# Hybrid block: gated FFNs, mLSTM and HGRN mixer, cross-attention, norms

A Trainium2 kernel in Tile, and a series of changes to it. Each change is traced through the code, then its result is given.

The kernel holds the 256 rows of x in SBUF and runs a gated FFN, an mLSTM/HGRN mixer, cross-attention and a second FFN over them. Each weight unit is loaded into `wraw`, and each of its two pieces is split into a high part in `whi` and a low part in `wlo`, so that three matmuls per product accumulate in two `acc` tiles in PSUM. `run` walks `steps` and issues loads and splits ahead of the piece being multiplied, while `tick` and `flush` emit timed functions and background entries from `bg`. Operands and intermediates share the 22 slots of tag `s4`, scratch uses `s2` and `small`, and TensorE transposes and small products use the four banks of `tr`. The framework derives all semaphores from the tile accesses in code order, and a tile's slot is released after its last access.

## The inputs

The reference program's inputs, by name, type and shape:

~~~text
x: float32 [1, 256, 2048]
mem: float32 [1, 256, 2048]
norm_ffn1: float32 [1, 2048]
ffn1_w1: float32 [1, 2048, 5632]
ffn1_w3: float32 [1, 2048, 5632]
ffn1_w2: float32 [1, 5632, 2048]
norm_mix: float32 [1, 2048]
w_in: float32 [1, 2048, 11272]
mlstm_conv_w: float32 [1, 4, 1024]
mlstm_conv_b: float32 [1, 1024]
mlstm_ig_bias: float32 [1, 4]
mlstm_fg_bias: float32 [1, 4]
mlstm_head_norm: float32 [1, 1024]
hgrn_lb_logits: float32 [2, 1024]
hgrn_head_norm: float32 [1, 1024]
w_proj_m: float32 [1, 1024, 2048]
w_proj_h: float32 [1, 1024, 2048]
w_out: float32 [1, 2048, 2048]
norm_xattn: float32 [1, 2048]
norm_mem: float32 [1, 2048]
xattn_wq: float32 [1, 2048, 2048]
xattn_wkv: float32 [1, 2048, 4096]
xattn_wo: float32 [1, 2048, 2048]
norm_ffn2: float32 [1, 2048]
ffn2_w1: float32 [1, 2048, 5632]
ffn2_w3: float32 [1, 2048, 5632]
ffn2_w2: float32 [1, 5632, 2048]
norm_final: float32 [2048]
~~~

## The kernel

This version passes the check below. Parts that the changes do not touch are left out, as marked.

~~~python
from collections import deque
from contextlib import ExitStack
import numpy as np
import concourse.bacc as bacc
import concourse.bass as bass
import concourse.tile as tile
from concourse import mybir
from concourse._compat import with_exitstack
from concourse.bass_utils import run_bass_kernel_spmd
F32 = mybir.dt.float32
F32R = mybir.dt.float32r
AF = mybir.ActivationFunctionType
ALU = mybir.AluOpType
AX = mybir.AxisListType
PSUM = bass.MemoryType.PSUM
P = 128
T = 256
D = 2048
DFF = 5632
EPS = 1e-6
NEG = -1.0e30
LEVELS = (1, 2, 4, 8, 16, 32, 64)
QK_SCALE = 128 ** -0.5
C_ID, C_ONE, C_LE, C_GT, C_M0, C_M1, C_LV = 0, 128, 256, 384, 512, 641, 898
C_END = C_LV + 64 * len(LEVELS)
ROWS = [
    ("norm_ffn1", 16), ("norm_mix", 16), ("norm_xattn", 16), ("norm_mem", 16), ("norm_ffn2", 16),
    ("mlstm_head_norm", 8), ("hgrn_head_norm", 8), ("hgrn_lb_logits", 16),
    ("mlstm_conv_b", 8),
    ("mlstm_conv_w", 32),
# ... lines 31 to 43 left out
        right = np.flatnonzero((s[0] // l) % 2 == 1)
        c[:, C_LV + i * 64:C_LV + (i + 1) * 64] = (same & ((r // l) % 2 == 0))[:, right]
    return c
class Sub:
    def __init__(self, unit, index, mm):
        self.unit, self.index, self.mm = unit, index, mm
        self.hi = self.lo = None
class Unit:
    def __init__(self, wap, row0, nk, n0, n, nsub):
        self.wap, self.row0, self.nk, self.n0, self.n, self.nsub = wap, row0, nk, n0, n, nsub
        self.raw = None
class Block:
    SPLIT_AHEAD = 3
    LOAD_AHEAD = 9
    def __init__(self, ctx, tc, a, out):
        self.tc, self.nc, self.a, self.out = tc, tc.nc, a, out
        pool = lambda name, bufs, **kw: ctx.enter_context(tc.tile_pool(name=name, bufs=bufs, **kw))
        self.const = pool("const", 1)
        self.xp = pool("xp", 1)
        self.wraw = pool("wraw", 5)
        self.whi = pool("whi", 4)
        self.wlo = pool("wlo", 4)
        self.s4 = pool("s4", 22)
        self.s2 = pool("s2", 4)
        self.small = pool("small", 4)
        self.acc = pool("acc", 4, space=PSUM)
        self.tr = pool("tr", 4, space=PSUM)
        self.steps = []
        self.now = 0
        self.timed = []
        self.bg = deque()
        self.uid = 0
    def nm(self, s):
        self.uid += 1
        return f"{s}_{self.uid}"
    def t4(self, shape, dtype=F32, name="t"):
        return self.s4.tile(shape, dtype, name=self.nm(name), tag="s4")
    def t2(self, shape, dtype=F32, name="t"):
        return self.s2.tile(shape, dtype, name=self.nm(name), tag="s2")
    def sm(self, n, name="sm", tag=None, bufs=None):
        kw = {} if bufs is None else {"bufs": bufs}
        return self.small.tile([P, n], F32, name=self.nm(name), tag=tag or f"sm{n}", **kw)
    def ps(self, shape, name="ps"):
        return self.tr.tile(shape, F32, name=self.nm(name), tag="tr")
    def pacc(self, shape, name="pa"):
        return self.acc.tile(shape, F32, name=self.nm(name), tag="acc")
    def do(self, fn):
        self.steps.append(fn)
    def after(self, ticks, fn):
        self.timed.append((self.now + ticks, fn))
    def tick(self):
        self.now += 1
        due = [f for t, f in self.timed if t <= self.now]
        self.timed = [(t, f) for t, f in self.timed if t > self.now]
        for f in due:
            f()
        if self.bg:
            self.bg.popleft()()
    def flush(self, bg=True):
        while self.timed:
            due, self.timed = self.timed, []
            for _, f in sorted(due, key=lambda x: x[0]):
                f()
        while bg and self.bg:
            self.bg.popleft()()
    def load(self, u, parts=1):
        if u.raw is None:
            u.raw = self.wraw.tile([P, u.nk, u.n], F32, name=self.nm("wr"), tag="wr")
            src = u.wap[u.row0:u.row0 + u.nk * P, u.n0:u.n0 + u.n].rearrange("(k p) n -> p k n", p=P)
            step = u.nk // parts
            for k in range(0, u.nk, step):
                self.nc.sync.dma_start(u.raw[:, k:k + step, :], src[:, k:k + step, :])
    def split(self, s):
        if s.hi is not None:
            return
        u = s.unit
        self.load(u)
        nk = u.nk // u.nsub
        raw = u.raw[:, s.index * nk:(s.index + 1) * nk, :]
        s.hi = self.whi.tile([P, nk, u.n], F32R, name=self.nm("wh"), tag="wh")
        s.lo = self.wlo.tile([P, nk, u.n], F32R, name=self.nm("wl"), tag="wl")
        self.nc.scalar.copy(s.hi, raw)
        self.nc.vector.tensor_sub(s.lo, raw, s.hi.bitcast(F32))
    def run(self):
        subs = [s for s in self.steps if isinstance(s, Sub)]
        i = 0
        for st in self.steps:
            if not isinstance(st, Sub):
                st()
                continue
            for s in subs[i:i + self.LOAD_AHEAD + 1]:
                self.load(s.unit)
            for s in subs[i:i + self.SPLIT_AHEAD + 1]:
                self.split(s)
            st.mm(st.hi, st.lo)
# ... lines 139 to 141 left out
    def gemm_nat(self, ops, wap, n0, n, evac, kts=None, row0=0, late=0):
# ... lines 143 to 146 left out
        def mm_for(k0, nk):
            def mm(hi, lo, ts=(0, 1)):
                if k0 == 0:
                    box["ps"] = [self.pacc([P, n]) for _ in range(2)]
                if k0 >= nkt - 2 * late and len(ts) == 2:
                    ts = (0,)
                    box.setdefault("late", []).append(lambda: mm(hi, lo, (1,)))
                for j in range(nk):
                    kt = k0 + j
                    xh, xl = pairs[kt // 4]
                    for t in ts:
                        sl = slice(t * P, (t + 1) * P)
                        a_h, a_l = xh[:, kt % 4, sl], xl[:, kt % 4, sl]
                        o = box["ps"][t]
                        nc.tensor.matmul(o, a_h, hi[:, j, :], start=(kt == 0), stop=False)
                        nc.tensor.matmul(o, a_h, lo[:, j, :], start=False, stop=False)
                        nc.tensor.matmul(o, a_l, hi[:, j, :], start=False, stop=(kt == nkt - 1))
            return mm
        for k0 in range(0, nkt, 4):
            u = Unit(wap, row0 + k0 * P, 4, n0, n, 2)
            for q in range(2):
                self.steps.append(Sub(u, q, mm_for(k0 + 2 * q, 2)))
        if not late:
            self.do(lambda: evac(box["ps"]))
            return
        def finish():
            evac(box["ps"], (0,))
            for f in box["late"]:
                f()
            evac(box["ps"], (1,))
        self.do(finish)
    def gemm_tr(self, ops, wap, n0, evac):
# ... lines 179 to 181 left out
        def mm_for(k0, nk):
            def mm(hi, lo):
                if k0 == 0:
                    box["ps"] = [self.pacc([P, T]) for _ in range(2)]
                for j in range(nk):
                    kt = k0 + j
                    xh, xl = ops[kt // 4][0][:, kt % 4, :], ops[kt // 4][1][:, kt % 4, :]
                    for c in range(2):
                        sl = slice(c * P, (c + 1) * P)
                        o = box["ps"][c]
                        nc.tensor.matmul(o, hi[:, j, sl], xh, start=(kt == 0), stop=False)
                        nc.tensor.matmul(o, hi[:, j, sl], xl, start=False, stop=False)
                        nc.tensor.matmul(o, lo[:, j, sl], xh, start=False, stop=(kt == nkt - 1))
            return mm
        for k0 in range(0, nkt, 8):
            u = Unit(wap, k0 * P, 8, n0, 256, 2)
            for q in range(2):
                self.steps.append(Sub(u, q, mm_for(k0 + 4 * q, 4)))
        self.do(lambda: evac(box["ps"]))
    def turn(self, src, gain, dst, halves=(0, 1)):
        nc = self.nc
        hi, lo = dst
        for h in halves:
            ps = self.ps([P, 2, T])
            for j in range(2):
                for t in range(2):
                    c = (2 * h + j) * P
                    nc.tensor.transpose(ps[:, j, t * P:(t + 1) * P], src(t)[:, c:c + P], self.ident)
            if gain is None:
                nc.scalar.copy(hi[:, 2 * h:2 * h + 2, :], ps)
                nc.vector.tensor_sub(lo[:, 2 * h:2 * h + 2, :], ps, hi[:, 2 * h:2 * h + 2, :].bitcast(F32))
            else:
                for j in range(2):
                    k = 2 * h + j
                    g = gain[:, k:k + 1]
                    nc.scalar.activation(hi[:, k, :], ps[:, j, :], AF.Copy, scale=g)
                    nc.vector.scalar_tensor_tensor(
                        lo[:, k, :], in0=ps[:, j, :], scalar=g, in1=hi[:, k, :].bitcast(F32),
                        op0=ALU.mult, op1=ALU.subtract)
    def pair(self):
        return (self.t4([P, 4, T], F32R, "oh"), self.t4([P, 4, T], F32R, "ol"))
    def turn_later(self, src, gain, dst, ticks=1):
        self.after(ticks, lambda: self.turn(src, gain, dst, (0,)))
        self.after(ticks + 1, lambda: self.turn(src, gain, dst, (1,)))
    def turn_on_vector(self, src, gain, dst, ticks=1):
        nc = self.nc
        box = {}
        sv = src.rearrange("p t (k j c) -> p t k j c", k=4, j=4)
        def blocks(i):
            if i == 0:
                box["t"] = self.t4([P, 4, T], name="tt")
            dv = box["t"].rearrange("p k (t i c) -> p t k i c", t=2, i=4)
            for j in range(4):
                nc.vector.transpose(dv[32 * j:32 * j + 32, :, :, i, :], sv[32 * i:32 * i + 32, :, :, j, :])
        def parts():
            hi, lo = dst
            tt = box["t"]
            if gain is None:
                nc.scalar.copy(hi, tt)
                nc.vector.tensor_sub(lo, tt, hi.bitcast(F32))
                return
            for k in range(4):
                g = gain[:, k:k + 1]
                nc.scalar.activation(hi[:, k, :], tt[:, k, :], AF.Copy, scale=g)
                nc.vector.scalar_tensor_tensor(lo[:, k, :], in0=tt[:, k, :], scalar=g, in1=hi[:, k, :].bitcast(F32),
                                               op0=ALU.mult, op1=ALU.subtract)
        for i in range(4):
            self.after(ticks + i, lambda i=i: blocks(i))
        self.after(ticks + 4, parts)
    def setup(self):
        nc, a = self.nc, self.a
        c = self.const.tile([P, C_END], F32, name="cst")
# ... lines 254 to 256 left out
        self.m0, self.m1 = sl(C_M0, 129), sl(C_M1, 257)
        self.lv, at = [], C_LV
        for l in LEVELS:
            self.lv.append(sl(at, 64))
            at += 64
        self.mhalf = self.const.tile([P, 8], F32, name="mhalf")
        cols = self.const.tile([P, sum(n for _, n in ROWS)], F32, name="cols")
        self.col, groups, at = {}, [], 0
        for name, n in ROWS:
            if len(groups) < 2 or at + n - groups[-1][0][1] > P:
                groups.append([])
            groups[-1].append((name, at, n))
            self.col[name] = cols[:, at:at + n]
            at += n
        self.stages = []
        def load(group):
            st = self.const.tile([P, P], F32, name=self.nm("stage"))
            first = group[0][1]
            for name, o, n in group:
                src = a[name]
                dims = " ".join("abc"[:len(src.shape)])
                src = src.rearrange(f"{dims} -> ({dims})")
                nc.scalar.dma_start(st[o - first:o - first + n, :], src.rearrange("(k p) -> k p", p=P))
            end = group[-1][1] + group[-1][2]
            def turn():
                ps = self.ps([P, P])
                n = end - first
                nc.tensor.transpose(ps[:, :n], st[:n, :], self.ident[:n, :n])
                nc.vector.tensor_copy(cols[:, first:end], ps[:, :n])
            return turn
        nc.scalar.dma_start(self.ident, a["consts"][:, :P])
        turn_first = load(groups[0])
        nc.vector.memset(self.mhalf, -0.5)
        def rest():
            nc.scalar.dma_start(c[:, P:], a["consts"][:, P:])
            turns = [load(g) for g in groups[1:]]
            self.gbias = self.const.tile([P, 8], F32, name="gbias")
            nc.scalar.dma_start(self.gbias[:, 0:4], a["mlstm_ig_bias"][0].partition_broadcast(P))
            nc.scalar.dma_start(self.gbias[:, 4:8], a["mlstm_fg_bias"][0].partition_broadcast(P))
            def finish():
                for t in turns:
                    t()
                self.lower_bounds()
# ... lines 300 to 302 left out
    def lower_bounds(self):
        nc = self.nc
        l0, l1 = self.col["hgrn_lb_logits"][:, 0:8], self.col["hgrn_lb_logits"][:, 8:16]
        w = self.const.tile([P, 5, 8], F32, name="lbw")
        self.lb = self.const.tile([P, 8], F32, name="lb")
        self.oml = self.const.tile([P, 8], F32, name="oml")
# ... lines 309 to 319 left out
    def load_x(self):
        nc = self.nc
        self.x = [self.xp.tile([P, 2, 512], F32, name=f"x{c}") for c in range(4)]
        units = []
        for st in self.steps:
            if isinstance(st, Sub) and st.unit not in units:
                units.append(st.unit)
            if len(units) == 3:
                break
# ... lines 329 to 337 left out
    def rstd_of(self, ss, n, dim):
        nc = self.nc
        ms = self.sm(n, "ms")
        nc.vector.tensor_scalar(ms, ss, 1.0 / dim, EPS, op0=ALU.mult, op1=ALU.add)
        r = self.sm(n, "rstd", tag=f"rstd{n}")
        nc.gpsimd.tensor_tensor(r, ms, self.mhalf[:, :n], op=ALU.pow)
        return r
    def squares(self, src, ss_col):
        junk = self.t2([P, 512], name="junk")
        self.nc.scalar.activation(junk[:, :src.shape[-1]], src, AF.Square, accum_out=ss_col)
    class Norm:
        pass
    def norm_begin(self, gain):
        n = self.Norm()
        n.ss = self.small.tile([P, 2, 4], F32, name=self.nm("ss"), tag="ss")
        n.gain = None if gain is None else self.col[gain]
        n.ops = [None] * 4
        n.count = 0
        return n
    def norm_chunk(self, n, c, ticks=1):
        if n.gain is not None:
            n.ops[c] = self.pair()
            g = n.gain[:, 4 * c:4 * c + 4]
            if c < 3:
                self.turn_on_vector(self.x[c], g, n.ops[c], ticks)
            else:
                self.turn_later(lambda t: self.x[c][:, t, :], g, n.ops[c], ticks)
        self.squares_of(n, c)
    def squares_of(self, n, c):
        for t in range(2):
            self.squares(self.x[c][:, t, :], n.ss[:, t, c:c + 1])
        n.count += 1
        if n.count == 4:
            s = self.sm(2, "sst")
            self.nc.vector.tensor_reduce(s, n.ss, axis=AX.X, op=ALU.add)
            n.rstd = self.rstd_of(s, 2, D)
# ... lines 374 to 383 left out
    def ffn(self, norm, w1, w3, w2, chunk_done, end=False):
        nc = self.nc
        ops = LazyOps(lambda: norm().ops)
        for f0, f1 in ((0, 6), (6, 11)):
            us = [None] * (f1 - f0)
            for f in range(f0, f1):
                box = {}
                def evac_a(ps, box=box):
                    box["s"] = self.t4([P, 2, 512], name="sil")
                    for t in range(2):
                        nc.scalar.activation(box["s"][:, t, :], ps[t], AF.Silu, scale=norm().rstd[:, t:t + 1])
                def evac_b(ps, box=box, f=f, us=us, f0=f0):
                    s = box["s"]
                    for t in range(2):
                        nc.vector.scalar_tensor_tensor(
                            s[:, t, :], in0=ps[t], scalar=norm().rstd[:, t:t + 1], in1=s[:, t, :],
                            op0=ALU.mult, op1=ALU.mult)
                    us[f - f0] = self.pair()
                    self.turn_on_vector(s, None, us[f - f0])
                self.gemm_nat(ops, w1, f * 512, 512, evac_a)
                self.gemm_nat(ops, w3, f * 512, 512, evac_b)
            for c in range(4):
                last = f1 == 11
                def evac(ps, ts=(0, 1), c=c, last=last):
                    done = (lambda: chunk_done(c, ts)) if end else (lambda: chunk_done(c))
                    self.add_to_x(c, ps, 0.5, done if last else None, ts)
                self.gemm_nat(LazyOps(lambda us=us: us, f1 - f0), w2, c * 512, 512, evac, row0=f0 * 512,
                              late=4 if end and last and c == 3 else 0)
    def row_scale(self, n):
# ... lines 413 to 415 left out
        for t in range(2):
            nc.vector.tensor_scalar(d[:, t, :], self.ident, n.rstd[:, t:t + 1], None, op0=ALU.mult)
            nc.tensor.matmul(ps[:, t * P:(t + 1) * P], self.ones, d[:, t, :], start=True, stop=True)
        self.R = self.const.tile([P, T], F32, name="rowscale")
        nc.vector.tensor_copy(self.R, ps)
    def mixer(self, norm, chunk_done):
# ... lines 422 to 424 left out
        H = [dict(), dict()]
        M = {}
        self.Y = {"h": [None] * 2, "m": [None] * 2}
        def start():
            self.row_scale(norm())
        first = [True]
        def scaled(dst, ps):
            if first[0]:
                start()
                first[0] = False
            nc.vector.tensor_mul(dst, ps, self.R)
        for g in range(4):
            b, hh = g // 2, 2 * (g % 2)
            def evac_f(ps, b=b, hh=hh):
                if hh == 0:
                    H[b]["f"] = self.t4([P, 4, T], name="f")
                for c in range(2):
                    scaled(H[b]["f"][:, hh + c, :], ps[c])
            def evac_q(ps, b=b, hh=hh):
                if hh == 0:
                    H[b]["q"] = self.t4([P, 4, T], name="q")
                for c in range(2):
                    scaled(H[b]["q"][:, hh + c, :], ps[c])
                if hh == 2:
                    self.hgrn_levels(H[b], b)
            self.gemm_tr(ops, w, 4104 + g * 256, evac_f)
            self.gemm_tr(ops, w, 3080 + g * 256, evac_q)
        def nat_evac(box, key, j, func=None, n=512):
            def evac(ps):
                r = norm().rstd
                box[key][j] = self.t4([P, 2, n], name=key)
                for t in range(2):
                    nc.scalar.activation(box[key][j][:, t, :], ps[t], func or AF.Copy, scale=r[:, t:t + 1])
            return evac
        HB = {"v": [None] * 2, "g": [None] * 2}
# ... lines 460 to 464 left out
        MO = [None] * 2
        def evac_o(j):
            def evac(ps):
                r = norm().rstd
                if j == 0:
                    for i in range(2):
                        MO[i] = self.t4([P, 2, 512], name="mo")
                lo = 344 * j
                hi = min(lo + 344, 1024)
# ... lines 474 to 479 left out
                if j == 2:
                    gs = self.small.tile([P, 2, 8], F32, name=self.nm("gs"), tag="gs")
# ... lines 482 to 490 left out
        for key, base in (("q", 0), ("k", 512)):
            for g in range(2):
                def evac_c(ps, key=key, g=g, base=base):
                    if g == 0:
                        M[key] = self.t4([P, 4, T], name="m" + key)
                    for c in range(2):
# ... lines 497 to 500 left out
                        ch = base // P + h
                        self.bg.append(lambda raw=raw, h=h, ch=ch: self.conv(raw, M[key][:, h, :], ch))
                self.gemm_tr(ops, w, base + g * 256, evac_c)
        self.do(lambda: self.bg.extend(self.mlstm_scores(M)))
        MV = {"v": [None] * 2}
# ... lines 506 to 509 left out
        G = {}
        for c in range(4):
            for key, base in (("gm", 7176), ("gh", 9224)):
                def evac_g(ps, key=key):
                    r = norm().rstd
                    G[key] = self.t4([P, 2, 512], name=key)
                    for t in range(2):
                        nc.scalar.activation(G[key][:, t, :], ps[t], AF.Sigmoid, scale=r[:, t:t + 1])
# ... lines 518 to 520 left out
            def evac_m(ps):
                for t in range(2):
                    nc.vector.tensor_mul(G["gm"][:, t, :], ps[t], G["gm"][:, t, :])
            def evac_h(ps, c=c):
                gm, gh = G["gm"], G["gh"]
                for t in range(2):
                    nc.vector.tensor_mul(gh[:, t, :], ps[t], gh[:, t, :])
                    nc.vector.tensor_add(gm[:, t, :], gm[:, t, :], gh[:, t, :])
                merged[c] = self.pair()
                if c < 3:
                    self.turn_on_vector(gm, None, merged[c])
                else:
                    self.turn_later(lambda t: gm[:, t, :], None, merged[c])
# ... lines 534 to 536 left out
            def evac(ps, c=c):
                self.add_to_x(c, ps, 1.0, lambda: chunk_done(c))
            self.gemm_nat(LazyOps(lambda: merged, 4), a["w_out"][0], 512 * c, 512, evac)
    def hgrn_levels(self, h, b):
        nc = self.nc
        S = {}
        flat = lambda t: t.rearrange("p h t -> p (h t)")
        def compact(l):
            S["qt", l] = self.t2([P, 512], name="qt")
            return S["qt", l]
        def prep_f():
            f = h["f"]
            nc.scalar.activation(f, f, AF.Sigmoid)
            for i in range(4):
                hd = 4 * b + i
                nc.vector.tensor_scalar(f[:, i, :], f[:, i, :], self.oml[:, hd:hd + 1], self.lb[:, hd:hd + 1],
                                        op0=ALU.mult, op1=ALU.add)
        def prep_k():
            S["k"] = self.t4([P, 4, T], name="k")
            nc.vector.tensor_scalar(S["k"], h["f"], 1.0, -QK_SCALE, op0=ALU.subtract, op1=ALU.mult)
            nc.scalar.activation(h["q"], h["q"], AF.Silu)
            qt = compact(1)
            nc.vector.tensor_mul(qt.rearrange("p (n l) -> p n l", l=1), halves(h["q"], 1)[1], halves(h["f"], 1)[1])
        def prep_g():
            nc.vector.tensor_scalar_max(h["f"], h["f"], 2.0 ** -60)
# ... lines 562 to 564 left out
            nc.gpsimd.memset(S["suf"], 0.0)
            S["kt"] = self.t4([P, 4, T], name="kt")
            nc.vector.tensor_copy(S["kt"], S["k"])
            S["at"] = self.t4([P, 2, 4, P], name="at")
            h["at"] = S["at"]
        def halves(t, l):
            v = flat(t).rearrange("p (n two l) -> p n two l", two=2, l=l)
            return v[:, :, 0, :], v[:, :, 1, :]
        def diag():
            for j in range(2):
                ps = self.ps([P, 4, P])
                sl = slice(j * P, (j + 1) * P)
                for i in range(4):
                    nc.tensor.matmul(ps[:, i, :], S["k"][:, i, sl], h["q"][:, i, sl], start=True, stop=True)
                nc.vector.tensor_mul(S["at"][:, j], ps, self.ident.unsqueeze(1).broadcast_to([P, 4, P]))
        def pick(i):
            l = LEVELS[i]
            kt, qt = S["k"] if l == 1 else S["kt"], S["qt", l]
            ps = self.ps([P, 2, 4, 64])
            for j in range(2):
                for g in range(4):
                    nc.tensor.matmul(ps[:, j, g, :], kt[:, g, j * P:(j + 1) * P],
                                     qt[:, g * P + j * 64:g * P + j * 64 + 64], start=True, stop=True)
            msk = self.lv[i].bitcast(mybir.dt.int32).rearrange("p (n l) -> p n l", l=l)
            n = 64 // l
            for j in range(2):
                dst = S["at"][:, j].rearrange("p g (n two l) -> p g n two l", two=2, l=l)[:, :, :, 1, :]
                nc.vector.copy_predicated(dst, msk.unsqueeze(1).broadcast_to([P, 4, n, l]),
                                          ps[:, j].rearrange("p g (n l) -> p g n l", l=l))
        def merge(l):
            pl, pr = halves(S["pre"], l)
            sl, _ = halves(S["suf"], l)
            n = 1024 // (2 * l)
            nc.vector.tensor_add(sl, sl, pr[:, :, l - 1:l].broadcast_to([P, n, l]))
            nc.vector.tensor_add(pr, pr, pl[:, :, l - 1:l].broadcast_to([P, n, l]))
        def decay(l):
            _, pr = halves(S["pre"], l)
            sl, _ = halves(S["suf"], l)
            _, qr = halves(h["q"], l)
            kl, _ = halves(S["k"], l)
            qo = compact(l).rearrange("p (n l) -> p n l", l=l)
            ko, _ = halves(S["kt"], l)
            n = 1024 // (2 * l)
            ek = self.t2([P, n, l], name="ek")
# ... lines 609 to 612 left out
        def cross():
            ps = self.ps([P, 4, P])
            for i in range(4):
                nc.tensor.matmul(ps[:, i, :], S["kt"][:, i, 0:P], S["qt", 128][:, i * P:(i + 1) * P], start=True, stop=True)
            h["ax"] = self.small.tile([P, 4, P], F32, name=self.nm("ax"), tag="ax", bufs=2)
            nc.scalar.copy(h["ax"], ps)
        ths = [prep_f, prep_k, prep_g, diag, lambda: pick(0)]
        for i, l in enumerate(LEVELS):
            ths.append(lambda l=l: merge(l))
            ths.append(lambda l=l: decay(2 * l))
            ths.append((lambda i=i: pick(i + 1)) if i + 1 < len(LEVELS) else cross)
        self.bg.extend(ths)
    def hgrn_out(self, h, hb, b):
        nc = self.nc
        def one(t):
            ps = self.ps([P, 4, P])
            for i in range(4):
                v = [hb["v"][b][:, s, i * P:(i + 1) * P] for s in range(2)]
                if t == 0:
                    nc.tensor.matmul(ps[:, i, :], h["at"][:, 0, i, :], v[0], start=True, stop=True)
                else:
                    nc.tensor.matmul(ps[:, i, :], h["ax"][:, i, :], v[0], start=True, stop=False)
                    nc.tensor.matmul(ps[:, i, :], h["at"][:, 1, i, :], v[1], start=False, stop=True)
            sq = self.t2([P, 4, P], name="hsq")
            nc.scalar.activation(sq, ps, AF.Square)
            ss = self.sm(4, "hss")
            nc.vector.tensor_reduce(ss, sq, axis=AX.X, op=ALU.add)
            r = self.rstd_of(ss, 4, 128)
            y = hb["g"][b]
            for i in range(4):
                ys = y[:, t, i * P:(i + 1) * P]
                nc.vector.scalar_tensor_tensor(ys, in0=ps[:, i, :], scalar=r[:, i:i + 1], in1=ys,
                                               op0=ALU.mult, op1=ALU.mult)
        def turn(half):
            if half == 0:
                self.Y["h"][b] = self.pair()
            y = hb["g"][b]
            self.turn(lambda t: y[:, t, :], self.col["hgrn_head_norm"][:, 4 * b:4 * b + 4], self.Y["h"][b], (half,))
        return [lambda: one(0), lambda: one(1), lambda: turn(0), lambda: turn(1)]
    def conv(self, raw, dst, ch):
        nc = self.nc
        cw = self.col["mlstm_conv_w"]
        nc.vector.tensor_scalar(dst, raw[:, 0:T], cw[:, ch:ch + 1], None, op0=ALU.mult)
        for j in range(1, 4):
            nc.vector.scalar_tensor_tensor(dst, in0=raw[:, j:j + T], scalar=cw[:, 8 * j + ch:8 * j + ch + 1],
                                           in1=dst, op0=ALU.mult, op1=ALU.add)
        nc.scalar.activation(dst, dst, AF.Silu, bias=self.col["mlstm_conv_b"][:, ch:ch + 1])
    def mlstm_weights(self, m):
        nc = self.nc
        gs = m["gates"]
        m["mt"] = self.small.tile([P, 4, 2], F32, name="mt", tag="mt", bufs=1)
        m["nmt"] = self.small.tile([P, 4, 2], F32, name="nmt", tag="nmt", bufs=1)
        m["e"] = [None] * 4
        def logs():
            f = gs[:, :, 4:8]
            ab = self.small.tile([P, 2, 4], F32, name="fab", tag="fab", bufs=1)
            lf = self.small.tile([P, 2, 4], F32, name="lf", tag="lf", bufs=1)
# ... lines 670 to 674 left out
        def head(h):
            lf = [m["lf"][:, t, h:h + 1] for t in range(2)]
            ig = [gs[:, t, h:h + 1] for t in range(2)]
            di = self.small.tile([P, P], F32, name=self.nm("di"), tag="di", bufs=1)
            r0 = self.small.tile([P, 129], F32, name=self.nm("r0"), tag="r0", bufs=1)
            r1 = self.small.tile([P, 257], F32, name=self.nm("r1"), tag="r1", bufs=1)
            for t, r, o in ((0, r0, 0), (1, r1, 129)):
                nc.vector.tensor_scalar(di, self.ident, ig[t], None, op0=ALU.mult)
                nc.vector.scalar_tensor_tensor(r[:, o:o + P], in0=self.gt, scalar=lf[t], in1=di,
                                               op0=ALU.mult, op1=ALU.add)
            nc.vector.tensor_copy(r0[:, 128:129], lf[0])
            nc.vector.tensor_copy(r1[:, 0:129], lf[1].broadcast_to([P, 129]))
            p0 = self.ps([P, 129])
            p1 = self.ps([P, 257])
            nc.tensor.matmul(p0, self.le, r0, start=True, stop=True)
            nc.tensor.matmul(p1[:, 0:129], self.ones, r0, start=True, stop=False)
            nc.tensor.matmul(p1[:, 0:129], self.le, r1[:, 0:129], start=False, stop=True)
            nc.tensor.matmul(p1[:, 129:257], self.le, r1[:, 129:257], start=True, stop=True)
            e = self.small.tile([P, 129 + 257], F32, name=self.nm("ew"), tag="ew", bufs=4)
            m["e"][h] = e
            for t, p, msk, o, n in ((0, p0, self.m0, 0, 129), (1, p1, self.m1, 129, 257)):
                nc.vector.tensor_tensor_reduce(e[:, o:o + n], p, msk, 1.0, -3.0e38, ALU.add, ALU.max,
                                               accum_out=m["mt"][:, h, t:t + 1])
            nc.vector.tensor_scalar(m["nmt"][:, h, :], m["mt"][:, h, :], -1.0, None, op0=ALU.mult)
            for t, o, n in ((0, 0, 129), (1, 129, 257)):
                nc.scalar.activation(e[:, o:o + n], e[:, o:o + n], AF.Exp, bias=m["nmt"][:, h, t:t + 1])
        return [logs] + [lambda h=h: head(h) for h in range(4)]
    def mlstm_scores(self, m):
        nc = self.nc
        m["den"] = self.small.tile([P, 4, 2], F32, name="den", tag="den", bufs=1)
        m["st"] = [None] * 4
        def head(h):
            e = m["e"][h]
            q, k = m["q"][:, h, :], m["k"][:, h, :]
            p = self.ps([P, 384])
            nc.tensor.matmul(p[:, 0:128], q[:, 0:P], k[:, 0:P], start=True, stop=True)
            nc.tensor.matmul(p[:, 128:384], q[:, P:T], k, start=True, stop=True)
            s = self.t2([P, 384], name="ms")
            nc.vector.tensor_tensor_reduce(s[:, 0:128], p[:, 0:128], e[:, 0:128], QK_SCALE, 0.0, ALU.mult, ALU.add,
                                           accum_out=m["den"][:, h, 0:1])
            d2 = self.sm(2, "d2")
            for i, o in ((0, 129), (1, 258)):
                nc.vector.tensor_tensor_reduce(
                    s[:, 128 + 128 * i:256 + 128 * i], p[:, 128 + 128 * i:256 + 128 * i], e[:, o:o + 128],
                    QK_SCALE, 0.0, ALU.mult, ALU.add, accum_out=d2[:, i:i + 1])
            nc.vector.tensor_add(m["den"][:, h, 1:2], d2[:, 0:1], d2[:, 1:2])
            m["s"] = s
        def turn(h):
            s = m["s"]
            p = self.ps([P, 384])
            for i in range(3):
                nc.tensor.transpose(p[:, i * P:(i + 1) * P], s[:, i * P:(i + 1) * P], self.ident)
            st = m["e"][h][:, 0:384]
            nc.scalar.copy(st, p)
            m["st"][h] = st
        def den():
            d = m["den"]
            en = self.small.tile([P, 4, 2], F32, name="en", tag="en", bufs=1)
            nc.scalar.activation(en, m["nmt"], AF.Exp)
            nc.vector.scalar_tensor_tensor(d, in0=d, scalar=-1.0, in1=d, op0=ALU.mult, op1=ALU.max)
            nc.vector.tensor_max(d, d, en)
            nc.vector.reciprocal(d, d)
        ths = []
        for h in range(4):
            ths += [lambda h=h: head(h), lambda h=h: turn(h)]
        return ths + [den]
    def mlstm_out(self, m, mv, mo):
        nc = self.nc
        def head(h):
            st = m["st"][h]
            v = [mv["v"][h // 2][:, s, (h % 2) * 256:(h % 2) * 256 + 256] for s in range(2)]
            p = self.ps([P, 2, 256])
            nc.tensor.matmul(p[:, 0, :], st[:, 0:P], v[0], start=True, stop=True)
            nc.tensor.matmul(p[:, 1, :], st[:, P:2 * P], v[0], start=True, stop=False)
            nc.tensor.matmul(p[:, 1, :], st[:, 2 * P:3 * P], v[1], start=False, stop=True)
            ss = self.sm(2, "mss")
            for t in range(2):
                self.squares(p[:, t, :], ss[:, t:t + 1])
            rd = m["den"][:, h, :]
            nc.vector.tensor_mul(ss, ss, rd)
            nc.vector.tensor_mul(ss, ss, rd)
            r = self.rstd_of(ss, 2, 256)
            rr = self.sm(2, "mrr")
            nc.vector.tensor_mul(rr, r, rd)
            y = mo[h // 2]
            for t in range(2):
                ys = y[:, t, (h % 2) * 256:(h % 2) * 256 + 256]
                nc.vector.scalar_tensor_tensor(ys, in0=p[:, t, :], scalar=rr[:, t:t + 1], in1=ys,
                                               op0=ALU.mult, op1=ALU.mult)
        def turn(b, half):
            if half == 0:
                self.Y["m"][b] = self.pair()
            y = mo[b]
            self.turn(lambda t: y[:, t, :], self.col["mlstm_head_norm"][:, 4 * b:4 * b + 4], self.Y["m"][b], (half,))
        ths = []
        for b in range(2):
            ths += [lambda b=b: head(2 * b), lambda b=b: head(2 * b + 1)]
            ths += [lambda b=b: turn(b, 0), lambda b=b: turn(b, 1)]
        return ths
    def mem_prep(self):
        nc = self.nc
        mem, self.memT = [None] * 4, [None] * 4
        ss = self.small.tile([P, 2, 4], F32, name="memss", tag="memss", bufs=1)
        box = {}
        def ld(c):
            mem[c] = self.t4([P, 2, 512], name="mem")
            nc.sync.dma_start(mem[c], self.a["mem"][0][:, c * 512:(c + 1) * 512].rearrange("(t p) n -> p t n", p=P))
        def sq(c):
            for t in range(2):
                self.squares(mem[c][:, t, :], ss[:, t, c:c + 1])
            if c == 3:
                s = self.sm(2, "mst")
                nc.vector.tensor_reduce(s, ss, axis=AX.X, op=ALU.add)
                box["r"] = self.rstd_of(s, 2, D)
        def sc(c):
            for t in range(2):
                nc.vector.tensor_scalar(mem[c][:, t, :], mem[c][:, t, :], box["r"][:, t:t + 1], None, op0=ALU.mult)
            self.memT[c] = self.pair()
        def tn(c, half):
            self.turn(lambda t: mem[c][:, t, :], self.col["norm_mem"][:, 4 * c:4 * c + 4], self.memT[c], (half,))
        ths = [lambda c=c: ld(c) for c in range(4)] + [lambda c=c: sq(c) for c in range(4)]
        for c in range(4):
            ths += [lambda c=c: sc(c), lambda c=c: tn(c, 0), lambda c=c: tn(c, 1)]
        return ths
    def cross_attention(self, norm, chunk_done):
        nc, a = self.nc, self.a
# ... lines 801 to 803 left out
        K, V, Q, O = [None] * 4, [None] * 4, [None] * 4, [None] * 4
        scale = 512 ** -0.5
        def to(dst, h, g):
            def evac(ps):
                if g == 0:
                    dst[h] = self.t4([P, 4, T], name="kq")
                for c in range(2):
                    nc.scalar.copy(dst[h][:, 2 * g + c, :], ps[c])
            return evac
        def to_q(h, g):
            def evac(ps):
                if g == 0:
                    Q[h] = self.pair()
                hi, lo = Q[h]
                for c in range(2):
                    k = 2 * g + c
                    nc.scalar.copy(hi[:, k, :], ps[c])
                    nc.vector.tensor_sub(lo[:, k, :], ps[c], hi[:, k, :].bitcast(F32))
            return evac
        def parts(src, n, box, key):
            hi, lo = self.t4([P, n, 1024 // n], F32R, "ph"), self.t4([P, n, 1024 // n], F32R, "pl")
            nc.scalar.copy(hi, src)
            nc.vector.tensor_sub(lo, src, hi.bitcast(F32))
            box[key] = (hi, lo)
        def three(o, l, r, first, last):
            nc.tensor.matmul(o, l[0], r[0], start=first, stop=False)
            nc.tensor.matmul(o, l[0], r[1], start=False, stop=False)
            nc.tensor.matmul(o, l[1], r[0], start=False, stop=last)
        for h in range(4):
            for g in range(2):
                self.gemm_tr(mops, wkv, 512 * h + 256 * g, to(K, h, g))
        for h in range(4):
            def evac_v(ps, h=h):
                V[h] = self.t4([P, 2, 512], name="v")
                for t in range(2):
                    nc.scalar.copy(V[h][:, t, :], ps[t])
            self.gemm_nat(mops, wkv, 2048 + 512 * h, 512, evac_v)
        S = {}
# ... lines 842 to 861 left out
        def turn(h):
            pr = S["pr"]
            p = self.ps([P, 2, T])
            for mt in range(2):
                for t in range(2):
                    nc.tensor.transpose(p[:, mt, t * P:(t + 1) * P], pr[:, t, mt * P:(mt + 1) * P], self.ident)
            hi = self.s2.tile([P, 2, T], F32R, name=self.nm("pth"), tag="s2")
            lo = self.s2.tile([P, 2, T], F32R, name=self.nm("ptl"), tag="s2")
            nc.scalar.copy(hi, p)
            nc.vector.tensor_sub(lo, p, hi.bitcast(F32))
            S["pt"] = (hi, lo)
        def out(h, half):
            pt = S["pt"]
            if half == 0:
                O[h] = self.pair()
            hi, lo = O[h]
            p = self.ps([P, 2, T])
            for j in range(2):
                d = 2 * half + j
                for mt in range(2):
                    three(p[:, j, :], [x[:, mt, d * P:(d + 1) * P] for x in S["v"]], [x[:, mt, :] for x in pt],
                          mt == 0, mt == 1)
            sl = slice(2 * half, 2 * half + 2)
            nc.scalar.copy(hi[:, sl, :], p)
            nc.vector.tensor_sub(lo[:, sl, :], p, hi[:, sl, :].bitcast(F32))
        for h in range(4):
# ... lines 888 to 891 left out
            self.do(lambda h=h: self.bg.extend([
                lambda: parts(V[h], 2, S, "v"), lambda: scores(h), lambda: None, lambda: turn(h),
                lambda: out(h, 0), lambda: out(h, 1)]))
        for c in range(4):
            def evac(ps, c=c):
                self.add_to_x(c, ps, 1.0, lambda: chunk_done(c))
            self.gemm_nat(LazyOps(lambda: O, 4), wo, 512 * c, 512, evac)
    def build(self):
        nc, a = self.nc, self.a
        N = {}
        def begin(name):
            if name not in N:
                N[name] = self.norm_begin(name if name != "final" else None)
            return N[name]
        gf = []
        def first(turn_gains):
            self.load_x()
            n = begin("norm_ffn1")
            n.ops = [self.pair() for _ in range(4)]
            src = lambda c: (lambda t: self.x[c][:, t, :])
            turn_gains()
            for i in range(8):
                c, h = i // 2, i % 2
                fn = lambda c=c, h=h: self.turn(src(c), n.gain[:, 4 * c:4 * c + 4], n.ops[c], (h,))
                if i < 2:
                    fn()
# ... lines 918 to 921 left out
        def done(name):
            return lambda c: self.norm_chunk(begin(name), c)
# ... lines 924 to 947 left out
        def gains():
            for c in range(2):
                g = self.t4([P, 1024], name="gf")
                nc.scalar.dma_start(g, a["norm_final"][c * 1024:(c + 1) * 1024].partition_broadcast(P))
                gf.extend([g[:, 0:512], g[:, 512:1024]])
        self.ffn(lambda: N["norm_ffn2"], a["ffn2_w1"][0], a["ffn2_w3"][0], a["ffn2_w2"][0], done_last, end=True)
        n = len(self.steps)
        self.steps.insert(n - 60, gains)
        first(turn_gains)
        self.run()
    def insert_mem(self):
        subs = [i for i, s in enumerate(self.steps) if isinstance(s, Sub)]
        self.steps.insert(subs[-28], lambda: self.bg.extend(self.mem_prep()))
class LazyOps:
    def __init__(self, get, n=4):
        self.get, self.n = get, n
    def __len__(self):
        return self.n
    def __getitem__(self, i):
        return self.get()[i]
@with_exitstack
def hybrid_block(ctx: ExitStack, tc: tile.TileContext, args, out):
    Block(ctx, tc, args, out).build()
_INS = ['x', 'mem', 'norm_ffn1', 'ffn1_w1', 'ffn1_w3', 'ffn1_w2', 'norm_mix', 'w_in', 'mlstm_conv_w', 'mlstm_conv_b',
# ... lines 972 to 974 left out
def kernel(**inputs):
    nc = bacc.Bacc("TRN2", target_bir_lowering=False, num_devices=1)
    arrays, args = {}, {}
    for name in _INS + ["consts"]:
        a = constants() if name == "consts" else np.ascontiguousarray(inputs[name])
        arrays[f"in_{name}"] = a
        args[name] = nc.dram_tensor(f"in_{name}", a.shape, mybir.dt.from_np(a.dtype), kind="ExternalInput").ap()
    out = nc.dram_tensor("out_0", (1, T, D), F32, kind="ExternalOutput").ap()
# ... lines 983 to 987 left out
~~~

## The check

Each version is built for the chip and then run in the instruction-level simulator with its race detector on. The run must end, and the outputs must be finite and agree with the reference within bounds. A version can fail by a data race (a PSUM bank conflict among them), a semaphore race, a deadlock, NaN or inf, wrong values, a read of memory that it has not written, or a refusal by the build. The simulator fills memory that was never written with NaN and refuses most reads of bytes that still belong to an earlier tile. Tile gives a tile its slot at its first write; tiles of one tag take their slots in the order in which the code first writes them, while other ready work may be reordered; a deadlock over slots is found when the kernel is built.

## Change 1, to the kernel above

This one passes the check and is taken as given; a later change starts from it.

~~~diff
--- before.py
+++ after.py
@@ -53,16 +53,16 @@
         self.wap, self.row0, self.nk, self.n0, self.n, self.nsub = wap, row0, nk, n0, n, nsub
         self.raw = None
 class Block:
-    SPLIT_AHEAD = 3
-    LOAD_AHEAD = 9
+    SPLIT_AHEAD = 4
+    LOAD_AHEAD = 7
     def __init__(self, ctx, tc, a, out):
         self.tc, self.nc, self.a, self.out = tc, tc.nc, a, out
         pool = lambda name, bufs, **kw: ctx.enter_context(tc.tile_pool(name=name, bufs=bufs, **kw))
         self.const = pool("const", 1)
         self.xp = pool("xp", 1)
-        self.wraw = pool("wraw", 5)
-        self.whi = pool("whi", 4)
-        self.wlo = pool("wlo", 4)
+        self.wraw = pool("wraw", 4)
+        self.whi = pool("whi", 5)
+        self.wlo = pool("wlo", 5)
         self.s4 = pool("s4", 22)
         self.s2 = pool("s2", 4)
         self.small = pool("small", 4)
@@ -643,12 +643,10 @@
                 ys = y[:, t, i * P:(i + 1) * P]
                 nc.vector.scalar_tensor_tensor(ys, in0=ps[:, i, :], scalar=r[:, i:i + 1], in1=ys,
                                                op0=ALU.mult, op1=ALU.mult)
-        def turn(half):
-            if half == 0:
-                self.Y["h"][b] = self.pair()
-            y = hb["g"][b]
-            self.turn(lambda t: y[:, t, :], self.col["hgrn_head_norm"][:, 4 * b:4 * b + 4], self.Y["h"][b], (half,))
-        return [lambda: one(0), lambda: one(1), lambda: turn(0), lambda: turn(1)]
+        def turn():
+            self.Y["h"][b] = self.pair()
+            self.turn_on_vector(hb["g"][b], self.col["hgrn_head_norm"][:, 4 * b:4 * b + 4], self.Y["h"][b])
+        return [lambda: one(0), lambda: one(1), turn] + 3 * [lambda: None]
     def conv(self, raw, dst, ch):
         nc = self.nc
         cw = self.col["mlstm_conv_w"]
@@ -761,15 +759,13 @@
                 ys = y[:, t, (h % 2) * 256:(h % 2) * 256 + 256]
                 nc.vector.scalar_tensor_tensor(ys, in0=p[:, t, :], scalar=rr[:, t:t + 1], in1=ys,
                                                op0=ALU.mult, op1=ALU.mult)
-        def turn(b, half):
-            if half == 0:
-                self.Y["m"][b] = self.pair()
-            y = mo[b]
-            self.turn(lambda t: y[:, t, :], self.col["mlstm_head_norm"][:, 4 * b:4 * b + 4], self.Y["m"][b], (half,))
+        def turn(b):
+            self.Y["m"][b] = self.pair()
+            self.turn_on_vector(mo[b], self.col["mlstm_head_norm"][:, 4 * b:4 * b + 4], self.Y["m"][b])
         ths = []
         for b in range(2):
             ths += [lambda b=b: head(2 * b), lambda b=b: head(2 * b + 1)]
-            ths += [lambda b=b: turn(b, 0), lambda b=b: turn(b, 1)]
+            ths += [lambda b=b: turn(b)]
         return ths
     def mem_prep(self):
         nc = self.nc
~~~

## Change 2, to the kernel above

~~~diff
--- before.py
+++ after.py
@@ -53,16 +53,16 @@
         self.wap, self.row0, self.nk, self.n0, self.n, self.nsub = wap, row0, nk, n0, n, nsub
         self.raw = None
 class Block:
-    SPLIT_AHEAD = 3
-    LOAD_AHEAD = 9
+    SPLIT_AHEAD = 4
+    LOAD_AHEAD = 7
     def __init__(self, ctx, tc, a, out):
         self.tc, self.nc, self.a, self.out = tc, tc.nc, a, out
         pool = lambda name, bufs, **kw: ctx.enter_context(tc.tile_pool(name=name, bufs=bufs, **kw))
         self.const = pool("const", 1)
         self.xp = pool("xp", 1)
-        self.wraw = pool("wraw", 5)
-        self.whi = pool("whi", 4)
-        self.wlo = pool("wlo", 4)
+        self.wraw = pool("wraw", 4)
+        self.whi = pool("whi", 5)
+        self.wlo = pool("wlo", 5)
         self.s4 = pool("s4", 22)
         self.s2 = pool("s2", 4)
         self.small = pool("small", 4)
@@ -72,6 +72,7 @@
         self.now = 0
         self.timed = []
         self.bg = deque()
+        self.fill = deque()
         self.uid = 0
     def nm(self, s):
         self.uid += 1
@@ -91,8 +92,15 @@
         self.steps.append(fn)
     def after(self, ticks, fn):
         self.timed.append((self.now + ticks, fn))
+    def fill_one(self):
+        if self.fill:
+            self.fill.popleft()()
+    def fill_all(self):
+        while self.fill:
+            self.fill.popleft()()
     def tick(self):
         self.now += 1
+        self.fill_all()
         due = [f for t, f in self.timed if t <= self.now]
         self.timed = [(t, f) for t, f in self.timed if t > self.now]
         for f in due:
@@ -100,12 +108,14 @@
         if self.bg:
             self.bg.popleft()()
     def flush(self, bg=True):
+        self.fill_all()
         while self.timed:
             due, self.timed = self.timed, []
             for _, f in sorted(due, key=lambda x: x[0]):
                 f()
         while bg and self.bg:
             self.bg.popleft()()
+            self.fill_all()
     def load(self, u, parts=1):
         if u.raw is None:
             u.raw = self.wraw.tile([P, u.nk, u.n], F32, name=self.nm("wr"), tag="wr")
@@ -159,8 +169,11 @@
                         a_h, a_l = xh[:, kt % 4, sl], xl[:, kt % 4, sl]
                         o = box["ps"][t]
                         nc.tensor.matmul(o, a_h, hi[:, j, :], start=(kt == 0), stop=False)
+                        self.fill_one()
                         nc.tensor.matmul(o, a_h, lo[:, j, :], start=False, stop=False)
+                        self.fill_one()
                         nc.tensor.matmul(o, a_l, hi[:, j, :], start=False, stop=(kt == nkt - 1))
+                        self.fill_one()
             return mm
         for k0 in range(0, nkt, 4):
             u = Unit(wap, row0 + k0 * P, 4, n0, n, 2)
@@ -192,6 +205,7 @@
                         nc.tensor.matmul(o, hi[:, j, sl], xh, start=(kt == 0), stop=False)
                         nc.tensor.matmul(o, hi[:, j, sl], xl, start=False, stop=False)
                         nc.tensor.matmul(o, lo[:, j, sl], xh, start=False, stop=(kt == nkt - 1))
+                        self.fill_one()
             return mm
         for k0 in range(0, nkt, 8):
             u = Unit(wap, k0 * P, 8, n0, 256, 2)
@@ -581,16 +595,20 @@
             l = LEVELS[i]
             kt, qt = S["k"] if l == 1 else S["kt"], S["qt", l]
             ps = self.ps([P, 2, 4, 64])
+            msk = self.lv[i].bitcast(mybir.dt.int32).rearrange("p (n l) -> p n l", l=l)
+            n = 64 // l
+            def product(j, g):
+                nc.tensor.matmul(ps[:, j, g, :], kt[:, g, j * P:(j + 1) * P],
+                                 qt[:, g * P + j * 64:g * P + j * 64 + 64], start=True, stop=True)
+            def place():
+                for j in range(2):
+                    dst = S["at"][:, j].rearrange("p g (n two l) -> p g n two l", two=2, l=l)[:, :, :, 1, :]
+                    nc.vector.copy_predicated(dst, msk.unsqueeze(1).broadcast_to([P, 4, n, l]),
+                                              ps[:, j].rearrange("p g (n l) -> p g n l", l=l))
             for j in range(2):
                 for g in range(4):
-                    nc.tensor.matmul(ps[:, j, g, :], kt[:, g, j * P:(j + 1) * P],
-                                     qt[:, g * P + j * 64:g * P + j * 64 + 64], start=True, stop=True)
-            msk = self.lv[i].bitcast(mybir.dt.int32).rearrange("p (n l) -> p n l", l=l)
-            n = 64 // l
-            for j in range(2):
-                dst = S["at"][:, j].rearrange("p g (n two l) -> p g n two l", two=2, l=l)[:, :, :, 1, :]
-                nc.vector.copy_predicated(dst, msk.unsqueeze(1).broadcast_to([P, 4, n, l]),
-                                          ps[:, j].rearrange("p g (n l) -> p g n l", l=l))
+                    self.fill.append(lambda j=j, g=g: product(j, g))
+            self.fill.append(place)
         def merge(l):
             pl, pr = halves(S["pre"], l)
             sl, _ = halves(S["suf"], l)
~~~

The change resizes the weight pools and look-aheads, and makes `pick` queue its products and `place` in `fill`, which the gemm loops, `tick` and `flush` empty. Two things are to be checked: whether each queued product is emitted before `decay` rewrites `S["kt"]` and before `S["at"]` is read, and whether the four `wraw` slots serve a `LOAD_AHEAD` of 7 with every awaited release reachable.

`pick` appends eight `product` entries and then `place`; `fill_one` and `fill_all` both use `popleft`, so `place` comes last. `pick` is a `bg` entry, followed in `ths` by `merge(l)`, `decay(2 * l)` and the next `pick` or `cross`. `tick` calls `self.fill_all()` before `self.bg.popleft()()`, and `flush` calls it first and after every entry. All nine are thus emitted before `merge`, and so before `decay` writes `S["kt"]`. The last `pick` is drained before `cross`, which makes the `h["ax"]` that `hgrn_out` reads along with `h["at"]`.

A product between gemm matmuls writes `ps`, 2 x 4 x 64 floats, one bank of `tr`. The Trainium skill's page "PSUM — Partial Sum Buffer" limits the clearing by a starting matmul to that bank, so sums in `acc` stand.

Every `Unit` has two pieces. Iteration 2m + 1 loads unit m + 4 into the slot of unit m. Pieces 2m and 2m + 1 were split by iteration 2m - 3, or iteration 0. Piece i + 4 takes the `whi` slot of piece i - 1, multiplied one iteration earlier. Every such wait points backward.

Verdict: it passes the check.

Result: the version passed the check.

## Change 3, to the kernel above

~~~diff
--- before.py
+++ after.py
@@ -53,7 +53,7 @@
         self.wap, self.row0, self.nk, self.n0, self.n, self.nsub = wap, row0, nk, n0, n, nsub
         self.raw = None
 class Block:
-    SPLIT_AHEAD = 3
+    SPLIT_AHEAD = 4
     LOAD_AHEAD = 9
     def __init__(self, ctx, tc, a, out):
         self.tc, self.nc, self.a, self.out = tc, tc.nc, a, out
@@ -61,9 +61,9 @@
         self.const = pool("const", 1)
         self.xp = pool("xp", 1)
         self.wraw = pool("wraw", 5)
-        self.whi = pool("whi", 4)
-        self.wlo = pool("wlo", 4)
-        self.s4 = pool("s4", 22)
+        self.whi = pool("whi", 5)
+        self.wlo = pool("wlo", 5)
+        self.s4 = pool("s4", 20)
         self.s2 = pool("s2", 4)
         self.small = pool("small", 4)
         self.acc = pool("acc", 4, space=PSUM)
~~~

The change splits weights one piece further ahead, gives `whi` and `wlo` a fifth buffer each, and cuts `s4` from 22 buffers to 20. Two things are to be checked: whether the tiles of tag `s4` that are live together never need more than 20 slots, and whether five `whi` and `wlo` slots cover the pieces that `SPLIT_AHEAD` and the `late` closures keep alive.

In `ffn` the pass `(0, 6)` reads the four pairs of `n.ops`, eight tiles of tag `s4`, and the pass `(6, 11)` reads them again, so they stay live. Each `evac_b` adds a pair to `us`, and each of the four `w2` gemms reads all six pairs. For the sixth, `parts` runs `nc.scalar.copy(hi, tt)` and then `nc.vector.tensor_sub(lo, tt, hi.bitcast(F32))`. At that subtraction 8 + 10 + `hi` + `tt` fill the 20 slots, and `lo` is the 21st.

`tt` is freed only by the subtraction. The `w2` gemm for `c` = 0 reads that `lo` as `a_l` at `kt` 20 to 23, so its two accumulators stay open. Those for `c` = 1 stay likewise, which takes all four slots of `acc`. The gemms for `c` = 2 and 3 and for the second pass need accumulators after them, so the last reads of `us` and `n.ops` never come. `lo` waits for those reads, the reads for `acc`, and `acc` for `lo`.

Five `whi` and `wlo` slots hold pieces i to i + 4, and `late=4` keeps four; that place holds.

Verdict: it deadlocks.

Result: the version deadlocked.

~~~text
DeadlockException: Deadlock detected!
Tile ol_334_2061 (needed by I-2166, InstTensorTensor from kernel.py::241) is waiting for a slot of tag 's4' of pool 's4' (bufs=20); all of that tag's slots are held by oh_10_113, oh_12_115, oh_141_852, oh_189_1154, oh_237_1456, oh_285_1758, oh_333_2060, oh_6_109, oh_8_111, oh_93_550, ol_11_114, ol_13_116, ol_142_853, ol_190_1155, ol_238_1457, ol_286_1759, ol_7_110, ol_94_551, ol_9_112, tt_339_2080.
Tile wh_393_2445 (needed by I-2447, InstTensorCopy from kernel.py::125) is waiting for a slot of tag 'wh' of pool 'whi' (bufs=5); all of that tag's slots are held by wh_353_2185, wh_356_2203, wh_385_2393, wh_388_2411, wh_390_2427.
[cut]
~~~

## Change 4, to the kernel above

~~~diff
--- before.py
+++ after.py
@@ -53,16 +53,16 @@
         self.wap, self.row0, self.nk, self.n0, self.n, self.nsub = wap, row0, nk, n0, n, nsub
         self.raw = None
 class Block:
-    SPLIT_AHEAD = 3
-    LOAD_AHEAD = 9
+    SPLIT_AHEAD = 4
+    LOAD_AHEAD = 7
     def __init__(self, ctx, tc, a, out):
         self.tc, self.nc, self.a, self.out = tc, tc.nc, a, out
         pool = lambda name, bufs, **kw: ctx.enter_context(tc.tile_pool(name=name, bufs=bufs, **kw))
         self.const = pool("const", 1)
         self.xp = pool("xp", 1)
-        self.wraw = pool("wraw", 5)
-        self.whi = pool("whi", 4)
-        self.wlo = pool("wlo", 4)
+        self.wraw = pool("wraw", 4)
+        self.whi = pool("whi", 5)
+        self.wlo = pool("wlo", 5)
         self.s4 = pool("s4", 22)
         self.s2 = pool("s2", 4)
         self.small = pool("small", 4)
~~~

The change raises `SPLIT_AHEAD` to 4 with five buffers in `whi` and `wlo`, and lowers `LOAD_AHEAD` to 7 with four in `wraw`. Two things are to be checked: whether a load that needs a fifth `wraw` slot finds a unit whose two splits come earlier in the code, and whether `whi` and `wlo` hold all pieces split but not yet multiplied, the `late` ones included.

Both gemms build each `Unit` with two pieces, so unit m owns pieces 2m and 2m + 1. `subs[i:i + self.LOAD_AHEAD + 1]` spans eight pieces. At an even i these are four whole units. At i = 2m + 1 the slice reaches piece 2m + 8, the first of unit m + 4, and this load needs the slot of unit m. The last readers of that `raw` are the copy and subtraction in `split` for pieces 2m and 2m + 1. With `SPLIT_AHEAD` 4 they were emitted by iteration 2m - 3, or in iteration 0 for the first units, so the load waits only for earlier code.

In iteration i the pieces i to i + 4 are split, which is five. Piece i + 4 takes the slot of piece i - 1, whose `st.mm` the preceding iteration emitted. With `late=4` and 20 k-tiles, `k0` 12, 14, 16 and 18 hold four pieces until `finish`. They belong to the last gemm of the last `ffn`, no split follows, and four fit in five.

In bytes, one 8 KiB `wr` slot is exchanged for a `wh` and a `wl` slot of 4 KiB each.

Verdict: it passes the check.

Result: the version passed the check.

## Change 5, on top of change 2

~~~diff
--- before.py
+++ after.py
@@ -169,11 +169,8 @@
                         a_h, a_l = xh[:, kt % 4, sl], xl[:, kt % 4, sl]
                         o = box["ps"][t]
                         nc.tensor.matmul(o, a_h, hi[:, j, :], start=(kt == 0), stop=False)
-                        self.fill_one()
                         nc.tensor.matmul(o, a_h, lo[:, j, :], start=False, stop=False)
-                        self.fill_one()
                         nc.tensor.matmul(o, a_l, hi[:, j, :], start=False, stop=(kt == nkt - 1))
-                        self.fill_one()
             return mm
         for k0 in range(0, nkt, 4):
             u = Unit(wap, row0 + k0 * P, 4, n0, n, 2)
~~~

The change removes the three `fill_one` calls from `gemm_nat`, so queued products are emitted only in `gemm_tr`, `tick` and `flush`. Two things are to be checked: whether `fill_all` in `tick` and `flush` empties `fill` before the next background entry can touch `S["kt"]` or `S["at"]`, and whether each `place` is still emitted after all eight products that write its `ps`.

`fill` is filled only by `pick`, and `pick` runs as a `bg` entry. Entries are popped in two printed places. In `tick`, `self.fill_all()` stands above the timed functions and above `self.bg.popleft()()`. In `flush` it stands at the top and again after each `self.bg.popleft()()`. The entry behind a `pick` is `merge`, then `decay`, which writes `S["kt"]` and makes the next `S["qt", l]`, then the next `pick` or `cross`. Each of them therefore starts with `fill` empty, whether or not a gemm loop drained anything. The products also hold their own `kt` and `qt` as locals of `pick`, and nothing writes those tiles before the drain.

`pick` appends eight `product` entries, two `j` by four `g`, and then `place`. Both drains use `popleft`. A piece in `gemm_tr` makes 4 x 2 = 8 calls of `fill_one`, which emit the eight products and leave `place` to the next `tick` or `flush`. A piece in `gemm_nat` makes none, and `fill_all` emits all nine in order. `place` always follows the eight writes of its `ps`, and the framework makes its read wait for them.

Verdict: it passes the check.

Result: the version passed the check.

## Change 6, on top of change 1

~~~diff
--- before.py
+++ after.py
@@ -60,9 +60,9 @@
         pool = lambda name, bufs, **kw: ctx.enter_context(tc.tile_pool(name=name, bufs=bufs, **kw))
         self.const = pool("const", 1)
         self.xp = pool("xp", 1)
-        self.wraw = pool("wraw", 4)
-        self.whi = pool("whi", 5)
-        self.wlo = pool("wlo", 5)
+        self.wraw = pool("wraw", 5)
+        self.whi = pool("whi", 4)
+        self.wlo = pool("wlo", 4)
         self.s4 = pool("s4", 22)
         self.s2 = pool("s2", 4)
         self.small = pool("small", 4)
~~~

The change gives `wraw` five buffers and `whi` and `wlo` four, while `SPLIT_AHEAD` stays 4 and both outputs still turn by `turn_on_vector`. Two things are to be checked: whether a split that needs a fifth `whi` or `wlo` slot can wait for a matmul emitted after it, and whether the timed `parts` write each `self.Y` pair before a matmul reads it.

Iteration i splits up to piece i + 4 and then calls `st.mm` for piece i. Pieces i to i + 4 are five and the slots four, so the split of piece i + 4 waits for matmuls emitted after it. Those matmuls read piece i, split earlier, and operands whose writers precede this split in the code. None of them needs piece i + 4. Only the copy and the subtraction of that split are held, and other ready work may pass them, so the matmuls run and free the slot.

At the end `late=4` keeps the pieces with `k0` 12, 14, 16 and 18 until `finish`: four pieces in four slots. The last takes the slot of `k0` 10, whose matmuls are not deferred, and no split follows. `wraw` with five slots exceeds the four units that loads and splits require.

`turn_on_vector` places `blocks` 1 to 4 ticks and `parts` 5 ticks ahead through `self.now`. Buffer counts enter neither `after` nor `tick` nor `bg`, so the code order is that of the version it starts from, a passing one, where `parts` precedes the readers of each pair.

Verdict: it passes the check.

Result: the version passed the check.

## Change 7, on top of change 2

~~~diff
--- before.py
+++ after.py
@@ -108,7 +108,6 @@
         if self.bg:
             self.bg.popleft()()
     def flush(self, bg=True):
-        self.fill_all()
         while self.timed:
             due, self.timed = self.timed, []
             for _, f in sorted(due, key=lambda x: x[0]):
~~~

The change removes the `fill_all` call at the start of `flush`, so entries already in `fill` wait until the first background entry has run. Two things are to be checked: whether the timed functions and that background entry leave what the queued products and `place` use unchanged and unread, and whether entries left by a `flush` without background work are emitted before `S["at"]` is read.

In the printed lines the timed functions come from `turn_later` and `turn_on_vector`. They read the tile being turned and write an operand pair, a `tt` tile or a fresh `ps`; none is `S["kt"]`, `S["qt", l]` or `S["at"]`. The `bg` deque is first in, first out, and in `ths` the entry behind `pick(i)` is always `merge(l)` for the same level. So while `fill` holds work, `merge` is the head of `bg`. It writes halves of `S["suf"]` and `S["pre"]`, and no product or `place` touches either. After it, `flush` calls `self.fill_all()`, so the nine queued entries are emitted before `decay` rewrites `S["kt"]`.

A `flush` with `bg` false leaves both `fill` and that `merge` in place. If a later `tick` pops it, `self.fill_all()` stands above the pop; if a later `flush` does, `fill_all` follows it directly. Behind the last `pick` stand `merge(64)`, `decay(128)` and `cross`. The drain comes before `decay(128)`, hence before `cross` makes the `h["ax"]` that `hgrn_out` needs beside `h["at"]`. `S["at"]` is complete when it is read.

Verdict: it passes the check.

Result: the version passed the check.

## Change 8, on top of change 4

~~~diff
--- before.py
+++ after.py
@@ -60,10 +60,10 @@
         pool = lambda name, bufs, **kw: ctx.enter_context(tc.tile_pool(name=name, bufs=bufs, **kw))
         self.const = pool("const", 1)
         self.xp = pool("xp", 1)
-        self.wraw = pool("wraw", 4)
+        self.wraw = pool("wraw", 5)
         self.whi = pool("whi", 5)
         self.wlo = pool("wlo", 5)
-        self.s4 = pool("s4", 22)
+        self.s4 = pool("s4", 20)
         self.s2 = pool("s2", 4)
         self.small = pool("small", 4)
         self.acc = pool("acc", 4, space=PSUM)
~~~

The change gives `wraw` a fifth buffer and cuts `s4` from 22 buffers to 20, leaving both look-aheads as they are. Two things are to be checked: whether every `s4` tile can get one of 20 slots without waiting for a release that depends on its own first write, and whether the five `wraw` slots together with the other pools fit in SBUF.

`first` makes four pairs for `n.ops`, eight `s4` tiles, which every `w1` and `w3` gemm reads up to `f` = 10. At `f` = 5 of the pass `(0, 6)`, `us` holds five finished pairs, ten more, all still to be read by four `w2` gemms. For `f` = 5 the four `blocks` fill `tt`, which frees `s`; `parts` copies `tt` into `hi`, and 8 + 10 + 1 + 1 = 20 slots are taken. `nc.vector.tensor_sub(lo, tt, hi.bitcast(F32))` now asks for one more, and it is itself the last reader of `tt`.

Every other holder needs a later gemm. The `w2` gemms for `c` = 0 and 1 take the four `acc` slots and cannot pass `kt` 20, where `a_l` is the missing `lo`. Their accumulators are not evacuated, so `c` = 2, `c` = 3 and the second pass get none, and `us` and `n.ops` keep their slots. `lo` waits for itself.

For SBUF, the added `wr` slot is 4 x 512 floats, 8 KiB, and the two removed `s4` slots hold at least 1024 floats each, 8 KiB together. The space does not grow; the circle over slots decides.

Verdict: it deadlocks.

Result: the version deadlocked.

~~~text
DeadlockException: Deadlock detected!
Tile ol_333_2059 (needed by I-2164, InstTensorTensor from kernel.py::241) is waiting for a slot of tag 's4' of pool 's4' (bufs=20); all of that tag's slots are held by oh_10_113, oh_12_115, oh_140_850, oh_188_1152, oh_236_1454, oh_284_1756, oh_332_2058, oh_6_109, oh_8_111, oh_92_548, ol_11_114, ol_13_116, ol_141_851, ol_189_1153, ol_237_1455, ol_285_1757, ol_7_110, ol_93_549, ol_9_112, tt_338_2078.
Tile wh_392_2443 (needed by I-2445, InstTensorCopy from kernel.py::125) is waiting for a slot of tag 'wh' of pool 'whi' (bufs=5); all of that tag's slots are held by wh_352_2183, wh_355_2201, wh_384_2391, wh_387_2409, wh_389_2425.
[cut]
~~~
